# A change to a kernel

A Trainium2 kernel in raw Bass. Each change is traced through the code before it is run; then its result is given, and at the end why.

## The inputs

From the reference program:

~~~python
D_MODEL = 1024
BATCH = 1
SEQ = 128
DEPTH = 1
DEC_BATCH = 1
DEC_SEQ = 256
PAST_LEN = 128
GRID_W = 64
D_CONV = 512
CONV_W = 3
N_GLA_HEADS = 4
HEAD_DK = 128
HEAD_DV = 128
D_GLA_K = N_GLA_HEADS * HEAD_DK
D_GLA_V = N_GLA_HEADS * HEAD_DV
GLA_RANK = 16
GLA_GATE_NORM = 16.0
GLA_CHUNK = 64
N_EXPERTS = 64
TOP_K = 8
D_EXPERT = 256
D_SHARED = 256
ROUTED_SCALE = 2.5
EPS = 1e-6
SPLIT_SIZES = (D_CONV, D_CONV, D_CONV, D_GLA_K, D_GLA_K, D_GLA_V, D_GLA_V, GLA_RANK, GLA_RANK, D_MODEL, D_MODEL)
D_IN_PROJ = sum(SPLIT_SIZES)
kernel_name = "hybrid_diffusion_conv_gla_moe_step"
_drawn_inputs = setup_inputs
def setup_inputs(seed: int = 0) -> dict:
    key = jax.random.key(seed)
    ks = jax.random.split(key, 32)
    nrm = lambda i, shape, s: jax.random.normal(ks[i], shape, jnp.float32) * s
    L = DEPTH
    return {
        "x_prompt": nrm(0, (BATCH, SEQ, D_MODEL), 1.0),
        "x_sample": nrm(1, (DEC_BATCH, DEC_SEQ, D_MODEL), 1.0),
        "state_gla": nrm(2, (DEC_BATCH, DEPTH, 2, N_GLA_HEADS, HEAD_DK, HEAD_DV), 0.5),
        "c": nrm(3, (DEC_BATCH, D_MODEL), 1.0),
        "c_ctx": nrm(4, (D_MODEL,), 1.0),
        "w_mod": nrm(5, (L, D_MODEL, 6 * D_MODEL), 0.5 * D_MODEL ** -0.5),
        "b_mod": nrm(6, (L, 6 * D_MODEL), 0.02),
        "norm1_w": 1.0 + nrm(7, (L, D_MODEL), 0.02),
        "w_in": nrm(8, (L, D_MODEL, D_IN_PROJ), D_MODEL ** -0.5),
        "conv_w": nrm(9, (L, CONV_W, D_CONV), CONV_W ** -0.5),
        "conv_b": nrm(10, (L, D_CONV), 0.02),
        "w_decay": nrm(11, (L, 2, GLA_RANK, D_GLA_K), GLA_RANK ** -0.5),
        "b_decay": nrm(12, (L, 2, D_GLA_K), 0.1),
        "gla_norm_w": 1.0 + nrm(13, (L, N_GLA_HEADS, HEAD_DV), 0.02),
        "w_br_conv": nrm(14, (L, D_CONV, D_MODEL), D_CONV ** -0.5),
        "w_br_gla": nrm(15, (L, D_GLA_V, D_MODEL), D_GLA_V ** -0.5),
        "w_out": nrm(16, (L, D_MODEL, D_MODEL), D_MODEL ** -0.5),
        "norm2_w": 1.0 + nrm(17, (L, D_MODEL), 0.02),
        "w_router": nrm(18, (L, D_MODEL, N_EXPERTS), D_MODEL ** -0.5),
        "b_router": nrm(19, (L, N_EXPERTS), 0.01),
        "w_gate_e": nrm(20, (L, N_EXPERTS, D_MODEL, D_EXPERT), D_MODEL ** -0.5),
        "w_up_e": nrm(21, (L, N_EXPERTS, D_MODEL, D_EXPERT), D_MODEL ** -0.5),
        "w_down_e": nrm(22, (L, N_EXPERTS, D_EXPERT, D_MODEL), D_EXPERT ** -0.5),
        "w_gate_s": nrm(23, (L, D_MODEL, D_SHARED), D_MODEL ** -0.5),
        "w_up_s": nrm(24, (L, D_MODEL, D_SHARED), D_MODEL ** -0.5),
        "w_down_s": nrm(25, (L, D_SHARED, D_MODEL), D_SHARED ** -0.5),
        "final_norm_w": 1.0 + nrm(26, (D_MODEL,), 0.02),
    }
def setup_inputs(seed=0):
    import zlib
    import numpy as np
    out = dict(_drawn_inputs(seed))
    spreads = {}
    factors = {'state_gla': 7.984,
     'conv_b': 21.588,
     'gla_norm_w': 17.115,
     'final_norm_w': 21.423,
     'norm2_w': 4.194}
    for name, (base, spread) in spreads.items():
        noise = np.random.default_rng([zlib.crc32(name.encode()), seed]).standard_normal(out[name].shape)
        drawn = base * np.exp(spread * noise) if base else spread * noise
        out[name] = __import__('jax').numpy.asarray(drawn.astype(out[name].dtype))
    for name, factor in factors.items():
        out[name] = (out[name] * factor).astype(out[name].dtype)
    return out
~~~

## The kernel

This version passes the check below. Parts that the changes do not touch are left out, as marked.

~~~python
from contextlib import ExitStack
import concourse.bass as bass
from concourse import mybir
F32 = mybir.dt.float32
BF16 = mybir.dt.bfloat16
I32 = mybir.dt.int32
U8 = mybir.dt.uint8
ALU = mybir.AluOpType
ACT = mybir.ActivationFunctionType
AX = mybir.AxisListType
P = 128
D = 1024
KT = D // P
# ... lines 14 to 16 left out
NT = TOK // P
# ... lines 18 to 20 left out
DC = 512
CT = DC // P
# ... lines 23 to 46 left out
    n = len(big) + len(pairs)
    return [big.pop(0) if -(-i * BIG // n) < -(-(i + 1) * BIG // n) else pairs.pop(0) for i in range(n)]
QUADS = plan_quads()
NQ = len(QUADS)
NARROW = NE - (MIDDLE - BIG)
# ... lines 52 to 65 stand in the diff
def plan_jobs():
    jobs = [("mod", 0), ("modT",), ("cols",)]
    jobs += [("xT", k) for k in range(KT)]
    jobs += [("lr",)] + [("z", d, h) for d in range(2) for h in range(NH)]
    for name in ("u", "gc", "gb", "k", "q"):
        jobs += [(name, c) for c in range(CT)]
    jobs += [("v", t) for t in range(NT)]
    jobs += [("go", c) for c in range(CT)]
    jobs += [("kt", d, h) for d in range(2) for h in range(NH)]
    for h in range(NH):
        jobs += [("sc", d, h) for d in range(2)]
        jobs += [("up", d, h, i) for d in range(2) for i in range(2)]
        jobs += [("o", h)]
        if h:
# ... lines 80 to 87 stand in the diff
    for n in range(KT):
        jobs += [("mc", n), ("mg", n)]
    for t in range(NT):
        jobs += [("out", i, t) for i in range(2)]
        if t:
            jobs += [("hT", t - 1, i) for i in range(2)] + [("r", t - 1)]
    jobs += [("sgu", 0)] + [("hT", NT - 1, i) for i in range(2)] + [("r", NT - 1)]
    jobs += [("cnt",), ("pos",)]
    jobs += [("order",), ("sgu", 1), ("sgu", 2), ("ranks",)]
    jobs += [("shT", t) for t in range(NT)]
    jobs += [("sy", t, i) for t in range(NT) for i in range(2)]
    return jobs
def program(nc, x_prompt, x_sample, state_gla, c, c_ctx, w_mod, b_mod, norm1_w, w_in, conv_w, conv_b,
            w_decay, b_decay, gla_norm_w, w_br_conv, w_br_gla, w_out, norm2_w, w_router, b_router,
            w_gate_e, w_up_e, w_down_e, w_gate_s, w_up_s, w_down_s, final_norm_w,
            y_prompt, y_sample, new_state):
# ... lines 104 to 111 stand in the diff
        def sem(name):
            return ctx.enter_context(nc.semaphore(name))
        SIZE = 53200
        arena = ctx.enter_context(nc.sbuf_tensor("arena", [P, SIZE], F32))
        banks = [ctx.enter_context(nc.psum_tensor(f"bank{i}", [P, 512], F32)) for i in range(8)]
# ... lines 117 to 138 left out
        u_sb = at(a_mix, CT, TOK)
        gated_u = at(a_mix + 1536, CT, conv_rows)
        gb_sb = at(a_mix + 1536 + CT * conv_rows, CT, TOK)
# ... lines 142 to 146 left out
        y_conv = at(a_conv, CT, TOK)
# ... lines 148 to 185 left out
        x1 = at(a_cum, NT, D)
        a_h2 = take(3072)
        qry_f = at(a_h2, 2, NH, TOK)
        norm2_rows = at(a_h2, 512)
# ... lines 190 to 208 left out
        x_g = [at(a, D) for a in (a_x, a_x + D)]
# ... lines 210 to 224 left out
        scond = at(take(16), 2, KT)
# ... lines 226 to 246 left out
        before = arena[:, take(64):top[0]].bitcast(BF16)
# ... lines 248 to 253 left out
        sem_names = ("shared_in chosen_ready perm_ready order_ready vals_ready tokens_ready moe_done norm_w_in rows_in routed_ready final_sq final_sqrt final_ready ssil_ready state_done out_done zeroed scale_ready norm2_in small_in x_in state_in wd_in lr_in mod_b_in router_in x_again_in "
                     "act_chain dve_chain pool_chain mod_unit_used "
# ... lines 256 to 259 left out
        S = {n: sem(n) for n in sem_names}
        unit_in = [sem(f"unit_in{i}") for i in range(UNITS)]
        bank_full = [sem(f"bank_full{i}") for i in range(8)]
        bank_free = [sem(f"bank_free{i}") for i in range(8)]
        def bank(job):
# ... lines 265 to 270 stand in the diff
            ins.then_inc(bank_free[bank_of[job]], 1)
        w_in0, w_mod0 = w_in[0], w_mod[0]
        w_in_col = {"u": C_U, "gb": C_GB, "gc": C_GC, "q": C_Q, "k": C_K, "v": C_V, "go": C_GO,
                    "gbc": C_GBC, "gbg": C_GBG}
        def last_job(u):
            if u[0] == "mod":
                return ("mod", u[1])
# ... lines 278 to 284 left out
        def unit_source(u):
            if u[0] == "mod":
# ... lines 287 to 294 left out
        def unit_view(u):
            n = unit_at[u]
            v = ring[:, n % UNITS, :]
            if u[0] == "mod":
                return v
            if u[0] in ("wbc", "wbg"):
                return v.rearrange("p (k n) -> p k n", k=4)
            return v.rearrange("p (k n) -> p k n", k=KT)
        rows_all = arena[:, 0:NT * TOPK * D].rearrange("p (t k d) -> p t k d", t=NT, k=TOPK)
        rows_in_sem = [sem(f"rows_in{t}") for t in range(NT)]
        ex_names = ("picked onehot_done tab_done rows_ready rows_seen xtr_done xT_a xT_b gu_done sil_done act_done "
                    "actp_done actT_done y_done y_a y_b").split()
        X = []
        for n in range(2):
# ... lines 309 to 311 left out
            X.append(d)
        spill_ready = sem("spill_ready")
        experts = [(i, rank) for i, quad in enumerate(QUADS) for rank, off, width in quad]
        slot_of = {rank: j % NXS for j, (i, rank) in enumerate(experts)}
        turn_at = {rank: j // NXS + 1 for j, (i, rank) in enumerate(experts)}
# ... lines 317 to 321 left out
        def load_expert(eng, x, e, u):
            for n, w in enumerate((w_gate_e, w_up_e)):
# ... lines 324 to 327 left out
        def spill(eng, body):
            eng.wait_ge(S["tokens_ready"], 1)
            most = eng.value_load(most_i[0:1, 0:1], min_val=0, max_val=TOK)
            for c in range(TOK // ROWS):
                with eng.If(most > ROWS * c):
                    body(eng, X[1], c)
# ... lines 334 to 348 left out
        def gather_rows(pool, x, g, b):
            pool.sem_inc(x["rows_seen"], 1)
            pool.indirect_dma_start(out=x_g[b], out_offset=None, in_=h2_dram,
# ... lines 352 to 359 left out
        def rows_to_features(pe, b):
            for k in range(KT):
                ins = pe.transpose(banks[k // 4][:, P * (k % 4):P * (k % 4) + P], x_g[b][:, P * k:P * k + P], ident)
# ... lines 363 to 365 left out
        def features_b(act):
            return act.activation(x_T[:, 4:8, :], banks[1].rearrange("p (k s) -> p k s", s=P), ACT.Copy)
# ... lines 368 to 399 left out
        def sp_experts(sp, x):
            sp.wait_ge(S["order_ready"], 1)
            for j, (i, rank) in enumerate(experts):
                e = sp.value_load(order_i[0:1, rank:rank + 1], min_val=0, max_val=NE - 1)
                if j == 4:
                    full(sp, ("sy", NT - 1, 1))
# ... lines 406 to 412 stand in the diff
            pool.wait_ge(S["order_ready"], 1)
            pool.wait_ge(S["vals_ready"], 1)
            def prepare(i):
                if i >= 2:
                    pool.wait_ge(x["tab_done"], i - 1)
                for s, (rank, off, width) in enumerate(QUADS[i]):
                    e = pool.value_load(order_i[0:1, rank:rank + 1], min_val=0, max_val=NE - 1)
                    ins = pick(pool, i % 2, s, e)
                ins.then_inc(x["picked"], 1)
            def gather(i):
                if i >= 2:
                    pool.wait_ge(x["xtr_done"], i - 1)
                pool.wait_ge(x["rows_ready"], i + 1)
                gather_rows(pool, x, i % 4, i % 2)
            def scatter(i):
                pool.wait_ge(x["y_a"], i + 1)
                pool.wait_ge(x["y_b"], i + 1)
# ... lines 430 to 435 stand in the diff
            for i in range(NQ):
                if i:
                    scatter(i - 1)
                if i + 2 < NQ:
                    prepare(i + 2)
                    gather(i + 2)
            scatter(NQ - 1)
            for b in range(2):
                pool.wait_ge(x["scattered"][b], 16 * (NQ // 2))
            spill(pool, pool_spill)
# ... lines 446 to 451 stand in the diff
                for s, (rank, off, width) in enumerate(QUADS[i]):
# ... lines 453 to 466 stand in the diff
                    pe.wait_ge(x["w_gu"][slot_of[rank]], 32 * turn_at[rank])
                pe.wait_ge(x["xT_a"], i + 1)
                pe.wait_ge(x["xT_b"], i + 1)
                if i >= 2:
                    pe.wait_ge(x["act_done"], i - 1)
                gate_up(pe, banks[2 + i % 2], parts).then_inc(x["gu_done"], 1)
                if i + 2 < NQ:
                    look_up(i + 2)
                pe.wait_ge(x["act_done"], i + 1)
                if i:
                    pe.wait_ge(x["actT_done"], i)
                act_to_features(pe).then_inc(x["actp_done"], 1)
                if i + 1 < NQ:
                    transpose_x(i + 1)
                for rank, off, width in quad:
                    pe.wait_ge(x["w_dn"][slot_of[rank]], 16 * turn_at[rank])
                pe.wait_ge(x["actT_done"], i + 1)
                if i:
# ... lines 485 to 497 stand in the diff
                    act.wait_ge(x["actp_done"], i)
                silu(act, banks[2 + i % 2]).then_inc(x["sil_done"], 1)
                act.wait_ge(x["actp_done"], i + 1)
                if i:
# ... lines 502 to 508 stand in the diff
                    act.wait_ge(x["scattered"][i % 2], 16 * (i // 2))
                weighted_b(act, i % 2, i % 4).then_inc(x["y_b"], 1)
        def dve_experts(dve, x):
            def one_hot(i):
                dve.wait_ge(x["picked"], i + 1)
                if i >= 2:
                    dve.wait_ge(x["tab_done"], i - 1)
                for s, (rank, off, width) in enumerate(QUADS[i]):
                    ins = mark(dve, i % 2, s, off, width)
                ins.then_inc(x["onehot_done"], 1)
            def numbers(i):
                dve.wait_ge(x["tab_done"], i + 1)
                if i >= 4:
                    dve.wait_ge(x["scattered"][i % 2], 16 * (i // 2 - 1))
                row_numbers(dve, i % 4).then_inc(x["rows_ready"], 1)
            def x_half(i):
                dve.wait_ge(x["xtr_done"], i + 1)
# ... lines 526 to 536 stand in the diff
                dve.wait_ge(x["sil_done"], i + 1)
                silu_product(dve, banks[2 + i % 2]).then_inc(x["act_done"], 1)
                if i + 2 < NQ:
                    numbers(i + 2)
                if i + 1 < NQ:
                    x_half(i + 1)
                dve.wait_ge(x["y_done"], i + 1)
                if i >= 2:
                    dve.wait_ge(x["scattered"][i % 2], 16 * (i // 2))
                weighted_a(dve, i % 2, i % 4).then_inc(x["y_a"], 1)
# ... lines 547 to 566 left out
        def pe_spill(pe, x, c):
# ... lines 568 to 571 left out
            with pe.Fori(0, NE) as e:
# ... lines 573 to 576 left out
                rows_to_features(pe, 0).then_inc(x["xtr_done"], 1)
                pe.wait_ge(x["xT_a"], n + 1)
                pe.wait_ge(x["xT_b"], n + 1)
                pe.wait_ge(x["w_gu"][0], 32 * n + 32)
                gate_up(pe, banks[2], whole).then_inc(x["gu_done"], 1)
# ... lines 582 to 586 left out
        def act_spill(act, x, c):
            with act.Fori(0, NE) as e:
                n = e + NE * c
                act.wait_ge(x["xtr_done"], n + 1)
                features_b(act).then_inc(x["xT_b"], 1)
                act.wait_ge(x["gu_done"], n + 1)
# ... lines 593 to 597 left out
        def dve_spill(dve, x, c):
# ... lines 599 to 606 left out
            with dve.Fori(0, NE) as e:
# ... lines 608 to 612 left out
                dve.wait_ge(x["xtr_done"], n + 1)
# ... lines 614 to 618 left out
        def vector_part_a(dve, link):
# ... lines 620 to 623 left out
            link(dve.memset(at(a_mix + 1536, CT * conv_rows), 0.0))
# ... lines 625 to 640 left out
            link(dve.tensor_reduce(eye32, ident.rearrange("p (q r) -> p r q", r=32), AX.X, ALU.add))
# ... lines 642 to 644 left out
            def mod_bias(g):
                job = ("mod", g)
                full(dve, job)
                for q in range(4):
                    r = slice(32 * q, 32 * q + 2)
                    ins = dve.tensor_tensor(mod_rows[r, g, :], bank(job)[r, :], mod_rows[r, g, :], ALU.add)
                free(ins, job)
                drained(dve, job)
            mod_bias(0)
# ... lines 654 to 660 left out
            drained(dve, job)
# ... lines 662 to 665 left out
            drained(dve, job)
# ... lines 667 to 670 left out
            for k in range(0, KT, 2):
                job = ("xT", k)
                full(dve, job)
                for s, (a, b) in enumerate(((0, CTX), (CTX, TOK))):
# ... lines 675 to 686 left out
            drained(dve, ("z", 1, NH - 1))
# ... lines 688 to 714 left out
            for n in range(CT):
                job = ("gc", n)
                full(dve, job)
                drained(dve, ("u", n))
# ... lines 719 to 724 left out
                drained(dve, job)
            for n in range(CT):
# ... lines 727 to 733 left out
                                                  in1=conv_acc[:, 0:w], op0=ALU.mult, op1=ALU.add))
                drained(dve, ("gb", n))
                ctx_row, lat_rows = rows_of(conv_acc)
                dve.tensor_tensor(y_conv[:, n, 0:CTX], ctx_row, gb_sb[:, n, 0:CTX], ALU.mult)
# ... lines 738 to 749 stand in the diff
                full(dve, job)
                ins = dve.tensor_scalar(rms_o[:, h, :], bank(job)[:, 0:TOK], 1.0 / P, EPS, ALU.mult, ALU.add)
                free(ins, job)
                drained(dve, job)
            for h in range(NH):
# ... lines 755 to 760 left out
                for d in range(2):
# ... lines 762 to 772 left out
                    for n in (3, 4):
                        job = ("up", d, h, scan[n] % 2)
                        free(step(states[:, w, n - 1, :], states[:, w, n - 2, :], n), job)
                        drained(dve, job)
# ... lines 777 to 779 left out
                drained(dve, ("go", h))
# ... lines 781 to 783 left out
                drained(dve, job)
                if h:
                    norms(h - 1)
            dve.sem_inc(S["state_done"], 1)
            norms(NH - 1)
            dve.sem_inc(S["ro_ready"], 1)
            dve.wait_ge(S["sqrt_ready"], 1)
# ... lines 791 to 798 stand in the diff
                link(dve.scalar_tensor_tensor(out=mod_rows[r, 2, :], in0=mod_rows[r, 2, :], scalar=1.0,
                                              in1=norm2_rows[r, :], op0=ALU.add, op1=ALU.mult))
            dve.sem_inc(S["mod_ready"], 1)
            for n in range(KT):
                job = ("mc", n)
                full(dve, job)
                drained(dve, ("gbc", n))
# ... lines 806 to 809 left out
                drained(dve, ("gbg", n))
                ins = dve.tensor_tensor(g_gla[:, n, :], bank(job)[:, 0:TOK], g_gla[:, n, :], ALU.mult)
                free(ins, job)
                drained(dve, job)
                link(dve.tensor_tensor(merged[:, n, :], merged[:, n, :], g_gla[:, n, :], ALU.add))
            dve.sem_inc(S["merged_ready"], 1)
            dve.wait_ge(S["x_again_in"], 32)
            def residual(t):
                for i in range(2):
                    job = ("out", i, t)
                    full(dve, job)
                    drained(dve, ("bg1", SEQ_OF[t], i))
# ... lines 822 to 827 left out
                    drained(dve, job)
                    dve.tensor_tensor(x1[:, t, part], x1[:, t, part], tmp[:, n % 2, :], ALU.add).then_inc(S["x1_ready"], 1)
            def second_norm(t):
# ... lines 831 to 835 left out
                for i in range(2):
                    drained(dve, ("ba", SEQ_OF[t], i))
                    drained(dve, ("bb", SEQ_OF[t], i))
                link(dve.scalar_tensor_tensor(out=x1n, in0=x1[:, t, :], scalar=stat2[:, 11 + t:12 + t],
# ... lines 840 to 848 left out
            def choose(t):
                drained(dve, ("r", t))
# ... lines 851 to 868 left out
        def vector_part_b(dve, link):
            link(dve.tensor_tensor(scores, scores, chosen, ALU.mult))
            link(dve.tensor_reduce(weight_sum, scores, AX.X, ALU.add))
            link(dve.reciprocal(weight_sum, weight_sum))
            full(dve, ("cnt",))
            link(dve.scalar_tensor_tensor(out=key_row[0:NE, :], in0=bank(("cnt",))[0:NE, 0:NE], scalar=float(NE),
                                          in1=iota1[0:NE, 0:NE], op0=ALU.mult, op1=ALU.subtract))
            link(dve.scalar_tensor_tensor(out=key_col[0:NE, :], in0=bank(("cnt",))[0:NE, NE:NE + 1], scalar=float(NE),
# ... lines 877 to 879 left out
            link(dve.tensor_reduce(rank_col[0:NE, :], above[0:NE, :], AX.X, ALU.add))
# ... lines 881 to 884 left out
            free(dve.tensor_copy(count_row, bank(("cnt",))[:, 0:NE]), ("cnt",))
# ... lines 886 to 894 left out
            drained(dve, job)
# ... lines 896 to 900 left out
            for t in range(NT):
                dve.tensor_scalar(vals[:, t, :, 1], ones[:, 0:NE], tok_far[:, 0, t:t + 1], None, ALU.mult)
                dve.tensor_scalar(vals[:, t, :, 2], rank[:, t, :], tok_far[:, 1, t:t + 1], None, ALU.add)
            link(dve.scalar_tensor_tensor(out=vals[:, :, :, 3], in0=scores, scalar=ROUTED_SCALE,
# ... lines 905 to 917 stand in the diff
            link(dve.tensor_scalar(room, bank(job)[:, 0:NE], float(NARROW), 32.0, ALU.is_lt, ALU.mult))
            link(dve.tensor_tensor(count_row, count_row, room, ALU.subtract))
            for edge in (MIDDLE, BIG):
                ins = dve.tensor_scalar(above, bank(job)[:, 0:NE], float(edge), 32.0, ALU.is_lt, ALU.mult)
                if edge == BIG:
                    free(ins, job)
                    drained(dve, job)
# ... lines 925 to 929 left out
            link(dve.tensor_reduce(most_f, count_row, AX.X, ALU.max))
            link(dve.tensor_scalar(most_f, most_f, -32.0, 0.0, ALU.add, ALU.max))
            link(dve.tensor_copy(most_i, most_f))
            dve.sem_inc(S["tokens_ready"], 1)
            for t in range(NT):
# ... lines 935 to 943 stand in the diff
                r = rows_all[:, t]
                link(dve.tensor_tensor(r[:, 0:4, :], r[:, 0:4, :], r[:, 4:8, :], ALU.add))
                link(dve.tensor_tensor(r[:, 0:2, :], r[:, 0:2, :], r[:, 2:4, :], ALU.add))
                link(dve.tensor_tensor(r[:, 0, :], r[:, 0, :], r[:, 1, :], ALU.add))
                link(dve.tensor_tensor(r[:, 0, :], r[:, 0, :], y_shared[:, t, :], ALU.add))
                link(dve.tensor_tensor(r[:, 0, :], r[:, 0, :], g2_rows[:, SEQ_OF[t], :], ALU.mult))
                link(dve.tensor_tensor(x1[:, t, :], x1[:, t, :], r[:, 0, :], ALU.add))
# ... lines 951 to 957 left out
                dve.scalar_tensor_tensor(out=x1[:, t, :], in0=x1[:, t, :], scalar=stat[:, t + 3:t + 4], in1=last_w,
# ... lines 959 to 961 left out
        def _(sp):
            for n, u in enumerate(units):
                if n >= UNITS:
                    old = units[n - UNITS]
                    if old[0] == "mod" and old[2] < KT - 1:
                        sp.wait_ge(S["mod_unit_used"], (KT - 1) * old[1] + old[2] + 1)
                    else:
                        full(sp, last_job(old))
                sp.dma_start(unit_view(u), unit_source(u)).then_inc(unit_in[n % UNITS], 16)
            sp.wait_ge(S["merged_ready"], 1)
            for n, w in enumerate((w_gate_s, w_up_s)):
# ... lines 973 to 980 left out
            sp_experts(sp, X[0])
# ... lines 982 to 986 left out
            for t in range(NT):
                sp.wait_ge(S["final_ready"], t + 1)
                dst = y_prompt[0] if t == 0 else y_sample[0, P * (t - 1):P * t, :]
                sp.dma_start(dst, x1[:, t, :]).then_inc(S["out_done"], 16)
            sp.wait_ge(S["out_done"], 16 * 4)
        @block.gpsimd
        def _(pool):
            count = [0]
            def link(ins):
                count[0] += 1
                ins.then_inc(S["pool_chain"], 1)
                pool.wait_ge(S["pool_chain"], count[0])
# ... lines 999 to 1015 left out
            link(pool.iota(iota_i, pattern=[[1, P]], base=1, channel_multiplier=0))
            link(pool.iota(part_i, pattern=[[0, 1]], base=0, channel_multiplier=1))
            link(pool.memset(ones_b, 1.0))
            link(pool.memset(before, 1.0))
# ... lines 1020 to 1029 stand in the diff
            def link(ins):
                count[0] += 1
                ins.then_inc(S["act_chain"], 1)
                act.wait_ge(S["act_chain"], count[0])
            act.dma_start(scond[:, 0, :], c_ctx.rearrange("(p k) -> p k", k=KT)).then_inc(S["small_in"], 16)
            act.dma_start(scond[:, 1, :], c.rearrange("b (p k) -> (b p) k", k=KT)).then_inc(S["small_in"], 16)
            act.dma_start(xn[:, 0, :], x_prompt[0]).then_inc(S["x_in"], 16)
            act.dma_start(xn[:, 1:3, :], x_sample[0].rearrange("(t p) d -> p t d", p=P)).then_inc(S["x_in"], 16)
            loads = [(0, norm1_w[0], 8), (8, norm2_w[0], 8), (28, conv_b[0], 4)]
# ... lines 1039 to 1045 left out
            link(act.activation(scond, scond, ACT.Silu))
# ... lines 1047 to 1074 left out
            for n in range(CT):
                full(act, ("u", n))
                free(act.activation(u_sb[:, n, :], bank(("u", n))[:, 0:TOK], ACT.Copy), ("u", n))
            drained(act, ("z", 1, NH - 1))
# ... lines 1079 to 1084 left out
            for n in range(CT):
                full(act, ("gb", n))
                free(act.activation(gb_sb[:, n, :], bank(("gb", n))[:, 0:TOK], ACT.Copy), ("gb", n))
# ... lines 1088 to 1093 left out
            for name, dst, scale in (("k", kT, 1.0), ("q", qT, float(P) ** -0.5)):
                for n in range(CT):
# ... lines 1096 to 1100 left out
            for n in range(CT):
                full(act, ("go", n))
                free(act.activation(y_gla[:, n, :], bank(("go", n))[:, 0:TOK], ACT.Silu), ("go", n))
# ... lines 1104 to 1106 left out
                    free(act.activation(k_tail[:, d, h, :], bank(("kt", d, h))[:, 0:TOK], ACT.Copy), ("kt", d, h))
            for h in range(NH):
                full(act, ("o", h))
                if h >= 2:
                    act.wait_ge(bank_full[bank_of[("ss", h - 2)]], turn_of[("ss", h - 2)] + 1)
# ... lines 1112 to 1129 stand in the diff
                    free(act.activation(g1_rows[:, s, 512 * i:512 * i + 512], bank(("bg1", s, i))[:, :], ACT.Copy),
                         ("bg1", s, i))
            act.wait_ge(S["out_done"], 16)
            for name, dst in (("bg2", g2_rows), ("ba", scale2_rows), ("bb", shift2_rows)):
                for s in range(2):
# ... lines 1135 to 1138 left out
            def second_norm(t):
                act.wait_ge(S["x1_ready"], 2 * t + 2)
                link(act.activation(junk, x1[:, t, :], ACT.Square, accum_out=stat[:, 8 + t:9 + t]))
# ... lines 1142 to 1161 left out
            features(1, 1)
            second_norm(2)
            router_scores(1)
            features(2, 1)
            router_scores(2)
# ... lines 1167 to 1172 stand in the diff
                    job = ("sy", t, i)
                    full(act, job)
                    free(act.activation(y_shared[:, t, 512 * i:512 * i + 512], bank(job)[:, :], ACT.Copy), job)
            act_experts(act, X[0])
            act.dma_start(last_w, final_norm_w.unsqueeze(0).to_broadcast([P, D])).then_inc(S["norm_w_in"], 16)
            spill(act, act_spill)
            for t in range(NT):
                act.wait_ge(S["routed_ready"], 2 * t + 1)
                act.activation(y_shared[:, t, :], x1[:, t, :], ACT.Square, accum_out=stat2[:, t:t + 1])\
# ... lines 1182 to 1185 left out
        def _(pe):
            used = [0]
            def arrived(u):
                n = unit_at[u]
                pe.wait_ge(unit_in[n % UNITS], 16 * (n // UNITS + 1))
            def start(job):
                if turn_of[job]:
                    pe.wait_ge(bank_free[bank_of[job]], turn_of[job])
# ... lines 1194 to 1212 stand in the diff
                    ps = start(job)
                    arrived(u)
                    w = unit_view(u)
                    for k in range(KT):
# ... lines 1217 to 1224 stand in the diff
            ps = start(job)
            for b in range(4):
                ins = pe.transpose(ps[:, P * b:P * b + P], mod_rows[:, 0, P * b:P * b + P], ident)
            finish(ins, job)
# ... lines 1229 to 1231 left out
            finish(pe.transpose(ps[:, 0:44], rows_in[0:44, :], ident[0:44, 0:44]), job)
            pe.wait_ge(S["xn_ready"], 1)
            for k in range(KT):
# ... lines 1235 to 1238 left out
                finish(ins, job)
# ... lines 1240 to 1242 left out
            for k in range(KT):
                drained(pe, ("xT", k))
                ins = pe.matmul(ps[0:32, 0:TOK], lrw[:, k, :], hT[:, k, :], start=(k == 0), stop=(k == KT - 1))
            finish(ins, job)
            drained(pe, ("lr",))
            pe.wait_ge(S["wd_in"], 32)
            for d in range(2):
                for h in range(NH):
                    job = ("z", d, h)
                    ps = start(job)
                    finish(pe.matmul(ps[:, 0:TOK], wd[0:32, d, P * h:P * h + P], lrT[0:32, :], start=True, stop=True), job)
            for name in ("u", "gc", "gb", "k", "q"):
                project(name, CT)
            for t in range(NT):
                job = ("v", t)
                ps = start(job)
                for i in range(2):
                    arrived(("v", i))
                    w = unit_view(("v", i))
                    for k in range(KT):
# ... lines 1263 to 1268 stand in the diff
                    job = ("kt", d, h)
                    ps = start(job)
                    pe.wait_ge(S["fac_ready"], 4 * d + 1)
                    for t in range(NT):
                        ins = pe.transpose(ps[:, P * t:P * t + P], tail_f[:, d, h, P * t:P * t + P], ident)
                    finish(ins, job)
            pe.wait_ge(S["fac_ready"], 8)
            pe.wait_ge(S["state_in"], 16)
            drained(pe, ("v", NT - 1))
            def sums(h):
# ... lines 1279 to 1281 left out
                finish(pe.matmul(ps[:, 0:TOK], ones, squares[:, h % 2, :], start=True, stop=True), job)
            for h in range(NH):
                for d in range(2):
# ... lines 1285 to 1289 left out
                    finish(ins, job)
                for d in range(2):
                    drained(pe, ("kt", d, h))
                    for i in range(2):
# ... lines 1294 to 1300 left out
                        finish(ins, job)
                job = ("o", h)
                ps = start(job)
                for d in range(2):
                    drained(pe, ("sc", d, h))
                    for t in range(NT):
                        pe.matmul(ps[:, P * t:P * t + P], v_sb[:, t, P * h:P * h + P],
                                  masked[:, h % 2, d, P * t:P * t + P],
                                  start=(d == 0 and t == 0), stop=False, skip_group_check=True)
                for d in range(2):
                    for i in range(2):
                        drained(pe, ("up", d, h, i))
# ... lines 1313 to 1316 left out
                    for n, (ch, st) in enumerate(starts):
                        ins = pe.matmul(ps[:, CHUNK * ch:CHUNK * ch + CHUNK], st,
                                        cum[:, d, h, CHUNK * ch:CHUNK * ch + CHUNK],
                                        start=False, stop=(d == 1 and n == 4), skip_group_check=True)
                finish(ins, job)
                if h:
                    sums(h - 1)
# ... lines 1324 to 1331 stand in the diff
                    job = ("bg1", s, i)
                    ps = start(job)
                    finish(pe.matmul(ps[:, :], sel[32 * i:32 * i + 2, s, :], mod_rows[32 * i:32 * i + 2, 1, :],
                                     start=True, stop=True), job)
            for name, off, part in (("bg2", 64, 2), ("ba", 0, 2), ("bb", 64, 1)):
                for s in range(2):
                    for i in range(2):
# ... lines 1339 to 1341 left out
                        finish(pe.matmul(ps[:, :], sel[r, s, :], mod_rows[r, part, :], start=True, stop=True), job)
            pe.wait_ge(S["gla_ready"], 1)
            for n in range(KT):
                for name, y in (("c", y_conv), ("g", y_gla)):
                    job, u = ("m" + name, n), ("wb" + name, n // 4)
                    ps = start(job)
                    arrived(u)
                    w = unit_view(u)
                    for k in range(CT):
                        ins = pe.matmul(ps[:, 0:TOK], w[:, k, P * (n % 4):P * (n % 4) + P], y[:, k, :],
                                        start=(k == 0), stop=(k == CT - 1))
                    finish(ins, job)
            pe.wait_ge(S["merged_ready"], 1)
            def project_out(t):
                for i in range(2):
                    job = ("out", i, t)
                    ps = start(job)
                    for j in range(2):
                        u = ("wo", 2 * i + j)
                        arrived(u)
                        w = unit_view(u)
# ... lines 1363 to 1365 left out
                    finish(ins, job)
            def to_features(t):
                pe.wait_ge(S["h2_ready"], t + 1)
                for i in range(2):
# ... lines 1370 to 1373 left out
                    finish(ins, job)
            def route(t):
                for i in range(2):
                    drained(pe, ("hT", t, i))
# ... lines 1378 to 1382 left out
                finish(ins, job)
            def shared_gate_up(t):
                job = ("sgu", t)
# ... lines 1386 to 1389 left out
                finish(ins, job)
# ... lines 1391 to 1400 left out
            job = ("cnt",)
# ... lines 1402 to 1406 left out
            finish(ins, job)
# ... lines 1408 to 1411 left out
                    pe.matmul(ps[:, NE * t:NE * t + NE], ones_b, chosen_b[:, u, :], start=(u == 0), stop=False)
                ins = pe.matmul(ps[:, NE * t:NE * t + NE], before, chosen_b[:, t, :], start=(t == 0), stop=True)
            finish(ins, job)
            job = ("order",)
# ... lines 1416 to 1422 stand in the diff
            pe.wait_ge(S["perm_ready"], 2)
            finish(pe.matmul(ps[:, 0:NE], ones[0:NE, :], below[0:NE, :], start=True, stop=True), job)
            for t in range(NT):
                job = ("shT", t)
                ps = start(job)
                pe.wait_ge(S["ssil_ready"], NT + t + 1)
# ... lines 1429 to 1434 stand in the diff
                    job = ("sy", t, i)
                    ps = start(job)
                    for k in range(2):
# ... lines 1438 to 1446 stand in the diff
            count = [0]
            def link(ins):
                count[0] += 1
                ins.then_inc(S["dve_chain"], 1)
                dve.wait_ge(S["dve_chain"], count[0])
            vector_part_a(dve, link)
            vector_part_b(dve, link)
_INS = ["x_prompt", "x_sample", "state_gla", "c", "c_ctx", "w_mod", "b_mod", "norm1_w", "w_in", "conv_w", "conv_b",
        "w_decay", "b_decay", "gla_norm_w", "w_br_conv", "w_br_gla", "w_out", "norm2_w", "w_router", "b_router",
        "w_gate_e", "w_up_e", "w_down_e", "w_gate_s", "w_up_s", "w_down_s", "final_norm_w"]
_OUTS = [((1, CTX, D), "float32"), ((1, LAT, D), "float32"), ((1, 1, 2, NH, P, P), "float32")]
def kernel(**inputs):
# ... lines 1459 to 1468 left out
    for i, (shape, dtype) in enumerate(_OUTS):
# ... lines 1470 to 1474 left out
~~~

## The check

Each version is built for the chip and then run in the instruction-level simulator with its race detector on. The run must end, and the outputs must be finite and agree with the reference within bounds. A version can fail by a data race, a semaphore race, a deadlock, NaN or inf, wrong values, a read of memory that it has not written, or a refusal by the build. The simulator fills memory that was never written with NaN and refuses most reads of bytes that still belong to an earlier tile.

## Change 1, to the kernel above

~~~diff
--- before.py
+++ after.py
@@ -52,14 +52,18 @@
 SCAN = {0: [0, 1, 2, 3, 4, 5], 1: [1, 0, 5, 4, 3, 2]}
 LAST = {0: CHUNK - 1, 1: 0}
 MID = {0: CHUNK // 2 - 1, 1: CHUNK // 2}
+def mods_after(unit):
+    places = [("u", 0), ("u", 1), ("gc", 0), ("gc", 1), ("gc", 1), ("gb", 0), ("gb", 1), ("gb", 1),
+              ("k", 0), ("k", 1), ("k", 1), ("q", 0), ("q", 1), ("q", 1), ("v", 1), ("v", 1)]
+    return [("mod", 1 + n // KT, n % KT) for n, place in enumerate(places) if place == unit]
 def plan_units():
     units = [("mod", 0, k) for k in range(KT)]
     for name in ("u", "gc", "gb", "k", "q", "v", "go"):
-        units += [(name, i) for i in range(2)]
+        for i in range(2):
+            units += [(name, i)]
+            units += mods_after((name, i))
     for name in ("gbc", "gbg"):
         units += [(name, i) for i in range(4)]
-    for g in (1, 2):
-        units += [("mod", g, k) for k in range(KT)]
     units += [("wbc", 0), ("wbg", 0), ("wbc", 1), ("wbg", 1)]
     units += [("wo", i) for i in range(4)]
     return units
@@ -80,8 +84,6 @@
             jobs += [("ss", h - 1)]
     jobs += [("ss", NH - 1)]
     jobs += [("gbc", n) for n in range(KT)] + [("gbg", n) for n in range(KT)]
-    for g in (1, 2):
-        jobs += [("mod", g)]
     jobs += [("bg1", s, i) for s in range(2) for i in range(2)]
     for name in ("bg2", "ba", "bb"):
         jobs += [(name, s, i) for s in range(2) for i in range(2)]
@@ -104,8 +106,13 @@
     units = plan_units()
     unit_at = {u: n for n, u in enumerate(units)}
     jobs = plan_jobs()
-    bank_of = {j: n % 8 for n, j in enumerate(jobs)}
-    turn_of = {j: n // 8 for n, j in enumerate(jobs)}
+    bank_of, turn_of = {("mod", 1): 6, ("mod", 2): 7}, {("mod", 1): 0, ("mod", 2): 0}
+    taken = [0] * 6 + [1] * 2
+    early, late = jobs.index(("go", CT - 1)) + 1, jobs.index(("cnt",))
+    for n, j in enumerate(jobs):
+        bank_of[j] = n % 6 if n < early else (n - early) % 8 if n < late else 2 + (n - late) % 5
+        turn_of[j] = taken[bank_of[j]]
+        taken[bank_of[j]] += 1
     h2_dram = nc.dram_tensor("h2_rows", [TOK, D], F32).ap()
     rows_dram = nc.dram_tensor("expert_rows", [TOK * TOPK, D], F32).ap()
     with ExitStack() as ctx:
@@ -265,6 +272,8 @@
             return banks[bank_of[job]]
         def full(eng, job):
             eng.wait_ge(bank_full[bank_of[job]], turn_of[job] + 1)
+        def last_in(b):
+            return [j for j in jobs if bank_of[j] == b][-1]
         def drained(eng, job):
             eng.wait_ge(bank_free[bank_of[job]], turn_of[job] + 1)
         def free(ins, job):
@@ -406,7 +415,7 @@
                 if j >= NXS:
                     sp.wait_ge(x["y_done"], experts[j - NXS][0] + 1)
                 load_expert(sp, x, e, j % NXS)
-        def pool_experts(pool):
+        def pool_experts(pool, link):
             x = X[0]
             bound["gather"] = pool.to_reg(TOK - 1)
             bound["scatter"] = pool.to_reg(TOK * TOPK - 1)
@@ -430,6 +439,8 @@
                 scatter_rows(pool, x, i % 4, i % 2)
             prepare(0)
             prepare(1)
+            link(pool.memset(x_g[0], 0.0))
+            link(pool.memset(x_g[1], 0.0))
             pool.wait_ge(S["h2_out"], 16 * NT)
             gather(0)
             gather(1)
@@ -446,6 +457,8 @@
             pool.sem_inc(S["moe_done"], 1)
         def pe_experts(pe, x):
             def look_up(i):
+                if i == 0:
+                    drained(pe, last_in(7))
                 pe.wait_ge(x["onehot_done"], i + 1)
                 if i:
                     pe.wait_ge(x["rows_ready"], i)
@@ -453,14 +466,16 @@
                     ins = table(pe, i % 2, s, off, width)
                 ins.then_inc(x["tab_done"], 1)
             def transpose_x(i):
+                if i == 0:
+                    drained(pe, last_in(0))
+                    drained(pe, last_in(1))
                 pe.wait_ge(x["gathered"][i % 2], 16 * (i // 2 + 1))
                 if i:
                     pe.wait_ge(x["xT_a"], i)
                     pe.wait_ge(x["xT_b"], i)
                 rows_to_features(pe, i % 2).then_inc(x["xtr_done"], 1)
-            look_up(0)
-            look_up(1)
-            transpose_x(0)
+            return look_up, transpose_x
+        def pe_loop(pe, x, look_up, transpose_x):
             for i, quad in enumerate(QUADS):
                 parts = [(off, width, slot_of[rank]) for off, width, rank in tiles(quad)]
                 for rank, off, width in quad:
@@ -485,13 +500,12 @@
                     pe.wait_ge(x["y_a"], i)
                     pe.wait_ge(x["y_b"], i)
                 down(pe, parts).then_inc(x["y_done"], 1)
+        def act_x_half(act, x, i):
+            act.wait_ge(x["xtr_done"], i + 1)
+            if i:
+                act.wait_ge(x["gu_done"], i)
+            features_b(act).then_inc(x["xT_b"], 1)
         def act_experts(act, x):
-            def x_half(i):
-                act.wait_ge(x["xtr_done"], i + 1)
-                if i:
-                    act.wait_ge(x["gu_done"], i)
-                features_b(act).then_inc(x["xT_b"], 1)
-            x_half(0)
             for i in range(NQ):
                 act.wait_ge(x["gu_done"], i + 1)
                 if i:
@@ -502,7 +516,7 @@
                     act.wait_ge(x["y_done"], i)
                 act_features(act).then_inc(x["actT_done"], 1)
                 if i + 1 < NQ:
-                    x_half(i + 1)
+                    act_x_half(act, x, i + 1)
                 act.wait_ge(x["y_done"], i + 1)
                 act.wait_ge(x["rows_ready"], i + 1)
                 if i >= 2:
@@ -526,11 +540,8 @@
                 if i:
                     dve.wait_ge(x["gu_done"], i)
                 features_a(dve).then_inc(x["xT_a"], 1)
-            one_hot(0)
-            one_hot(1)
-            numbers(0)
-            numbers(1)
-            x_half(0)
+            return one_hot, numbers, x_half
+        def dve_loop(dve, x, one_hot, numbers, x_half):
             for i in range(NQ):
                 if i + 2 < NQ:
                     one_hot(i + 2)
@@ -738,12 +749,14 @@
                 link(dve.tensor_tensor(y_conv[:, n, CTX:TOK].rearrange("p (r t) -> p r t", t=GRID), lat_rows,
                                        gb_sb[:, n, CTX:TOK].rearrange("p (r t) -> p r t", t=GRID), ALU.mult))
             dve.sem_inc(S["conv_done"], 1)
+            mod_bias(1)
             for d in range(2):
                 for n, f in enumerate((tail_f, key_f, qry_f, cum)):
                     dve.wait_ge(S["exp_ready"], 4 * d + n + 1)
                     src, job = (kT, ("k", NH - 1)) if n < 2 else (qT, ("q", NH - 1))
                     drained(dve, job)
                     dve.tensor_tensor(f[:, d], f[:, d], src, ALU.mult).then_inc(S["fac_ready"], 1)
+            mod_bias(2)
             dve.wait_ge(S["state_in"], 16)
             def norms(h):
                 job = ("ss", h)
@@ -791,8 +804,6 @@
             link(dve.reciprocal(rms_o, rms_o))
             link(dve.tensor_tensor(y_gla, y_gla, rms_o, ALU.mult))
             dve.sem_inc(S["gla_ready"], 1)
-            mod_bias(1)
-            mod_bias(2)
             dve.wait_ge(S["norm2_in"], 16 * 4)
             for q in range(2):
                 r = slice(32 * q, 32 * q + 2)
@@ -905,13 +916,21 @@
                                           in1=weight_sum.unsqueeze(2).to_broadcast([P, NT, NE]),
                                           op0=ALU.mult, op1=ALU.mult))
             dve.sem_inc(S["vals_ready"], 1)
-            for t in range(NT):
+            one_hot, numbers, x_half = dve_experts(dve, X[0])
+            def shared_product(t):
                 job = ("sgu", t)
                 full(dve, job)
                 dve.wait_ge(S["ssil_ready"], t + 1)
                 ins = dve.tensor_tensor(act_h[:, t, :], act_h[:, t, :], bank(job)[:, DE:2 * DE], ALU.mult)
                 free(ins, job)
                 drained(dve, job)
+            shared_product(0)
+            one_hot(0)
+            one_hot(1)
+            shared_product(1)
+            numbers(0)
+            numbers(1)
+            shared_product(2)
             dve.sem_inc(S["ssil_ready"], NT)
             job = ("ranks",)
             full(dve, job)
@@ -935,9 +954,10 @@
                 job = ("shT", t)
                 full(dve, job)
                 free(dve.tensor_copy(actT_h[:, t, :], bank(job)[:, 0:DE]), job)
+            x_half(0)
             for job in jobs[-6:]:
                 drained(dve, job)
-            dve_experts(dve, X[0])
+            dve_loop(dve, X[0], one_hot, numbers, x_half)
             spill(dve, dve_spill)
             for t in range(NT):
                 dve.wait_ge(rows_in_sem[t], 16)
@@ -1020,10 +1040,7 @@
             link(pool.affine_select(out=before, in_=before, compare_op=ALU.is_gt, fill=0.0, base=0,
                                     pattern=[[1, P]], channel_multiplier=-1))
             pool.sem_inc(S["consts"], 1)
-            pool.wait_ge(S["vals_ready"], 1)
-            link(pool.memset(x_g[0], 0.0))
-            link(pool.memset(x_g[1], 0.0))
-            pool_experts(pool)
+            pool_experts(pool, link)
         @block.scalar
         def _(act):
             count = [0]
@@ -1112,18 +1129,18 @@
                 act.activation(squares[:, h % 2, :], bank(("o", h))[:, 0:TOK], ACT.Square).then_inc(S["sq_ready"], 1)
             act.wait_ge(S["ro_ready"], 1)
             act.activation(rms_o, rms_o, ACT.Sqrt).then_inc(S["sqrt_ready"], 1)
+            act.dma_start(x1[:, 0, :], x_prompt[0]).then_inc(S["x_again_in"], 16)
+            act.dma_start(x1[:, 1:3, :], x_sample[0].rearrange("(t p) d -> p t d", p=P)).then_inc(S["x_again_in"], 16)
+            for q in range(2):
+                for s in range(2):
+                    r = 32 * q + s
+                    act.dma_start(norm2_rows[r:r + 1, :], norm2_w[:, 512 * q:512 * q + 512]).then_inc(S["norm2_in"], 16)
             act.wait_ge(S["state_done"], 1)
             act.dma_start(new_state[0, 0].rearrange("w h k v -> k (w h) v"), new_st).then_inc(S["out_done"], 16)
             for name, dst in (("gbc", g_conv), ("gbg", g_gla)):
                 for n in range(KT):
                     full(act, (name, n))
                     free(act.activation(dst[:, n, :], bank((name, n))[:, 0:TOK], ACT.Sigmoid), (name, n))
-            act.dma_start(x1[:, 0, :], x_prompt[0]).then_inc(S["x_again_in"], 16)
-            act.dma_start(x1[:, 1:3, :], x_sample[0].rearrange("(t p) d -> p t d", p=P)).then_inc(S["x_again_in"], 16)
-            for q in range(2):
-                for s in range(2):
-                    r = 32 * q + s
-                    act.dma_start(norm2_rows[r:r + 1, :], norm2_w[:, 512 * q:512 * q + 512]).then_inc(S["norm2_in"], 16)
             for s in range(2):
                 for i in range(2):
                     full(act, ("bg1", s, i))
@@ -1167,6 +1184,7 @@
             for t in range(NT):
                 full(act, ("sgu", t))
                 act.activation(act_h[:, t, :], bank(("sgu", t))[:, 0:DE], ACT.Silu).then_inc(S["ssil_ready"], 1)
+            act_x_half(act, X[0], 0)
             act.wait_ge(S["h2_out"], 16 * NT)
             for t in range(NT):
                 for i in range(2):
@@ -1194,19 +1212,17 @@
                 return bank(job)
             def finish(ins, job):
                 ins.then_inc(bank_full[bank_of[job]], 1)
-            def modulation(g):
-                job = ("mod", g)
-                ps = start(job)
-                for k in range(KT):
-                    u = ("mod", g, k)
-                    arrived(u)
-                    for q in range(4):
-                        ins = pe.matmul(ps[32 * q:32 * q + 2, :], scond[:, :, k], unit_view(u)[:, 512 * q:512 * q + 512],
-                                        start=(k == 0), stop=(k == KT - 1))
-                    if k == KT - 1:
-                        finish(ins, job)
-                    else:
-                        ins.then_inc(S["mod_unit_used"], 1)
+            def modulation(u):
+                job, k = ("mod", u[1]), u[2]
+                ps = bank(job) if k else start(job)
+                arrived(u)
+                for q in range(4):
+                    ins = pe.matmul(ps[32 * q:32 * q + 2, :], scond[:, :, k], unit_view(u)[:, 512 * q:512 * q + 512],
+                                    start=(k == 0), stop=(k == KT - 1), skip_group_check=True)
+                if k == KT - 1:
+                    finish(ins, job)
+                else:
+                    ins.then_inc(S["mod_unit_used"], 1)
             def project(name, ncols):
                 for n in range(ncols):
                     job, u = (name, n), (name, n // 2)
@@ -1217,8 +1233,12 @@
                         ins = pe.matmul(ps[:, 0:TOK], w[:, k, P * (n % 2):P * (n % 2) + P], hT[:, k, :],
                                         start=(k == 0), stop=(k == KT - 1))
                     finish(ins, job)
+                    if n % 2:
+                        for m in mods_after(u):
+                            modulation(m)
             pe.wait_ge(S["cond_ready"], 1)
-            modulation(0)
+            for k in range(KT):
+                modulation(("mod", 0, k))
             pe.wait_ge(S["consts"], 1)
             pe.wait_ge(S["mod_ready"], 1)
             job = ("modT",)
@@ -1263,6 +1283,9 @@
                         ins = pe.matmul(ps[:, 256 * i:256 * i + 256], hT[:, k, P * t:P * t + P], w[:, k, :],
                                         start=(k == 0), stop=(k == KT - 1))
                 finish(ins, job)
+            for i in range(2):
+                for m in mods_after(("v", i)):
+                    modulation(m)
             project("go", CT)
             for d in range(2):
                 for h in range(NH):
@@ -1324,8 +1347,6 @@
             sums(NH - 1)
             project("gbc", KT)
             project("gbg", KT)
-            for g in (1, 2):
-                modulation(g)
             pe.wait_ge(S["mod_ready"], 2)
             for s in range(2):
                 for i in range(2):
@@ -1416,7 +1437,10 @@
             ps = start(job)
             pe.wait_ge(S["perm_ready"], 1)
             finish(pe.matmul(ps[0:1, 0:NE], part_f[0:NE, :], perm[0:NE, :], start=True, stop=True), job)
+            look_up, transpose_x = pe_experts(pe, X[0])
             shared_gate_up(1)
+            look_up(0)
+            look_up(1)
             shared_gate_up(2)
             job = ("ranks",)
             ps = start(job)
@@ -1429,6 +1453,7 @@
                 for k in range(2):
                     ins = pe.transpose(ps[:, P * k:P * k + P], act_h[:, t, P * k:P * k + P], ident)
                 finish(ins, job)
+            transpose_x(0)
             for t in range(NT):
                 drained(pe, ("shT", t))
                 for i in range(2):
@@ -1438,9 +1463,9 @@
                         ins = pe.matmul(ps[:, :], actT_h[:, t, P * k:P * k + P],
                                         shared_w[:, 2, D * k + 512 * i:D * k + 512 * i + 512], start=(k == 0), stop=(k == 1))
                     finish(ins, job)
-            for job in jobs[-8:]:
+            for job in jobs[-5:]:
                 drained(pe, job)
-            pe_experts(pe, X[0])
+            pe_loop(pe, X[0], look_up, transpose_x)
             spill(pe, pe_spill)
         @block.vector
         def _(dve):
~~~

### Trace

1. Hunks, in order.
- `mods_after` and `plan_units`: 16 units `("mod", 1..2, k)` move between the u to v units of the ring.
- `plan_jobs`: jobs `("mod", 1)` and `("mod", 2)` leave the list.
- `bank_of`/`turn_of`: mod 1 and 2 get banks 6 and 7, turn 0. Early jobs use `n % 6`, middle jobs `(n - early) % 8`, late jobs `2 + (n - late) % 5`.
- `last_in(b)`: last listed job in a bank.
- Pool: memsets of `x_g` move after `prepare(1)`.
- PE, ACT and DVE experts: prologues become functions called earlier.
- `mod_bias(1)` and `mod_bias(2)` move before the scan.
- DVE: `shared_product`, `one_hot` and `numbers` interleave; `x_half(0)` comes earlier.
- ACT: the `x1` and `norm2_rows` loads move up; `act_x_half(0)` follows the Silu loop.
- PE: `modulation(u)` works per unit; `look_up` and `transpose_x(0)` come earlier; the final drain is `jobs[-5:]`.

2. Ring order. `mods_after(("u",0))` gives mod 1 k=0; `("gc",1)` gives k=3 and 4; `("gb",1)` gives k=6 and 7; `("v",1)` gives mod 2 k=6 and 7. PE calls `modulation` after each odd n of `project` and after all v jobs, so consumption follows load order. SP's wait `(KT - 1) * old[1] + old[2] + 1` for mod 1 k=0 is 8: seven increments come from mod 0 and one from this unit. Mod 2 k=6 waits for 21, which is 7·3. Each k=7 unit of mod 1 and mod 2 uses `full`, on bank 6 or 7 at 1. The counts agree.

3. Do mod 1 and mod 2 share a bank with other open groups? Early jobs use banks 0 to 5 only, and `taken` starts at 1 for banks 6 and 7, so the first middle job there waits `bank_free >= 1`, given by `mod_bias`. The eight matmuls of one bank are interleaved with other banks only, so `start=(k == 0)` clears no other group's bits.

4. Could moved `mod_bias(1)` hang? DVE reaches it after `conv_done`, which needed gb; PE issues mod 1 k=7 right after gb without waiting on it. `mod_bias(2)` follows the factors, which need q; mod 2 ends after v. The v jobs are freed outside the printed lines, but PE does not need DVE's later scan to get there. Closed.

5. Loads into `x1` and `norm2_rows`. `x1` sits on `a_cum`, and PE reads `cum` in the `o` matmuls. ACT now issues the load after `ro_ready`, which DVE raises after `norms(NH - 1)`, which waits for `ss` 3, which waits for the square of `o` 3. PE's reads are finished. `qry_f`, over `norm2_rows`, serves `sc`, which is masked before `o`. `state_done` precedes `norms(NH - 1)` on DVE too. No overlap is visible.

6. Middle banks, counted from `early`.
- `kt`: 8, offsets 0–7.
- Heads: 4·(2+4+1) + 3 + 1 = 32, up to 39.
- `gbc` and `gbg`: 16, up to 55.
- `bg1`: 4, up to 59; `bg2`, `ba`, `bb`: 12, up to 71.
- `mc`/`mg`: 16, up to 87.
- t=0: two `out`, 88–89. t=1: two `out`, two `hT`, one `r`, 90–94. t=2: the same, 95–99.
- `("sgu", 0)`: offset 100; `hT` of tile 2: 101 and 102; `r` 2: 103. `cnt` begins at 104.
So `("sgu", 0)` is in bank 100 % 8 = 4. `r` 2 is in bank 7.

7. Late banks: `cnt` 2, `pos` 3, `order` 4, `sgu` 1 in 5, `sgu` 2 in 6, `ranks` 2, `shT` 3, 4, 5, `sy` 6, 2, 3, 4, 5, 6. `order` is therefore the next tenant of bank 4 directly after `("sgu", 0)`. Before the change, `order` was six places after `sgu` 0 in an eight-bank rotation, in a different bank.

8. Who frees `("sgu", 0)`? The call is `free(ins, job)` in `shared_product(0)` on DVE, placed after `dve.sem_inc(S["vals_ready"], 1)`. PE's `order` runs `ps = start(job)`, which does `pe.wait_ge(bank_free[bank_of[job]], turn_of[job])`. Its turn is one above that of `sgu` 0, so PE stands there until `shared_product(0)` has completed.

9. Does DVE reach `shared_product(0)` without `order`? The lines that read bank `order` into `order_i` are left out, but their place can be bounded. GpSimd cannot touch PSUM, as the Trainium skill's PSUM page states, so the reader is ACT or DVE. ACT goes from `router_scores(2)` straight to the Silu loop over `sgu`, where `full(act, ("sgu", 1))` needs PE past `order`; then come `sy` and the experts, so no place for that read is visible there. In DVE a reader fits in the omitted stretches before `vals_ready`, or after `shared_product(2)`.

10. First case, reader before `vals_ready`: DVE waits on bank 4 full for `order`; PE waits on bank 4 free of `sgu` 0; the free comes later in DVE's own program. That is a cycle, PE to DVE to PE.

11. Second case, reader after `shared_product(2)`: `one_hot(0)` waits `picked >= 1`; Pool's `prepare(0)` follows `pool.wait_ge(S["order_ready"], 1)`; `order_ready` would come later on the DVE. DVE would then stall at `one_hot(0)`. Both placements hang.

12. Could the wait be met by another increment? `bank_free[4]` rises once per tenant, and `turn_of` counts tenants through `taken`, so all earlier tenants including `sgu` 0 must have freed. Every printed free is tied to its own job, so no spare count appears.

13. Remaining places. The prologue chain by itself is sound: `look_up(0)`, then `numbers(0)` gives `rows_ready` 1, then `look_up(1)`; `sgu` 1 is issued before `look_up(0)`. `transpose_x(0)` waits for `last_in(0)` and `last_in(1)`, and `gathered` implies `h2_out`. `jobs[-5:]` are the `sy` jobs in banks 2, 3, 4, 5 and 6, one each. The memsets of `x_g` still follow `vals_ready`. Aliases of `x_T` are left out.

14. Weighing. The stall at `order` needs no particular schedule, since the bank numbers are fixed when the program is built and PE executes in program order. It comes before any expert work where a hidden alias could matter. The forecast is a deadlock between PE's `start` of `order` and DVE.

Verdict before the run: it deadlocks (chance of passing: 6 in 100).

### Result

The version deadlocked.

~~~text
DeadlockException: Deadlock detected!
simulate(): machine quiescent with 9 timeline(s) still parked — deadlock:
  Core 0: PE waits for ACT, ACT waits for PE.
  The program has branches, so an instruction said to be still to come may never run.
  Core 0: PE is stuck at I-5066 (EventSemaphore, just before kernel.py:1439): bank_free4 (Sem171) is 20 and must be >= 21. ACT I-3271 (Activation, kernel.py:1193) would add 1, but comes 7 instructions after I-3258, where ACT is stuck; 3 more instructions would add to it.
  Core 0: ACT is stuck at I-3258 (Activation, kernel.py:1186): bank_full5 (Sem164) is 20 and must be >= 21. PE I-5076 (Matmult, kernel.py:1409) would add 1, but comes 9 instructions after I-5066, where PE is stuck; 2 more instructions would add to it.
  Core 0: DVE is stuck at I-8225 (TensorCopy, kernel.py:904): bank_full4 (Sem163) is 21 and must be >= 22. PE I-5067 (Matmult, kernel.py:1439) would add 1, but comes 1 instruction after I-5066, where PE is stuck; 2 more instructions would add to it.
  Core 0: SP is stuck at I-169 (TensorLoad, kernel.py:412): order_ready (Sem103) is 0 and must be >= 1. DVE I-8227 (EventSemaphore, just before kernel.py:909) would add 1, but comes 1 instruction after I-8225, where DVE is stuck.
  Core 0: PL is stuck at I-1386 (EventSemaphore, just before kernel.py:428): order_ready
~~~

## Trying a fix

Steps 8 and 10 found it: PE at I-5066 needs bank_free4 at 21, which shared_product(0) supplies after DVE's I-8225, itself waiting on bank_full4 for order. The late rotation set it off. Starting it at bank 5 keeps cnt, pos and order out of bank 4.

~~~diff
--- before.py
+++ after.py
@@ -111,5 +111,5 @@
     early, late = jobs.index(("go", CT - 1)) + 1, jobs.index(("cnt",))
     for n, j in enumerate(jobs):
-        bank_of[j] = n % 6 if n < early else (n - early) % 8 if n < late else 2 + (n - late) % 5
+        bank_of[j] = n % 6 if n < early else (n - early) % 8 if n < late else 2 + (n - late + 3) % 5
         turn_of[j] = taken[bank_of[j]]
         taken[bank_of[j]] += 1
~~~

Late banks become cnt 5, pos 6, order 2, sgu 1 and 2 in 3 and 4, ranks 5, shT 6, 2, 3, and sy 4, 5, 6, 2, 3, 4. Only sgu 2 waits for sgu 0, and DVE frees that without it. The last five sy still cover banks 2 to 6. The main risk is a second fault in the early expert prologue, such as an alias of x_T or x_g, which the deadlock hid. Chance of passing: 77 in 100.

The patched version passed the check.

The pass confirms that `order` now starts without the free of `sgu` 0, and that the deadlock hid no fault that the check can see; the patched version was not run on a chip. It cures the fault and keeps the whole change. `sgu` 2 now waits for `shared_product(0)`, where it had waited for `hT` of tile 2. Calling `shared_product(0)` at the head of `vector_part_b` is another likely place, untried.

## Why change 1 failed

A job that takes a PSUM bank waits for the free of the tenant before it, so the engine that owes that free may not first wait, directly or through another engine, for the new job. The rule comes from the counted waits in `start` and `full`. Before the change, `order` followed `hT` of tile 1 in its bank, drained long before. A chip would hang as well: the Trainium skill's page on hangs lists unsatisfiable semaphore waits as a cause.

The trace in hindsight. The forecast was right, with the right cause. Steps 6 to 8 found both tenants of bank 4, and step 10 closed the cycle. Step 9 could not see the read of order, as its line is left out; the message's TensorCopy on `bank_full4` places it before `vals_ready`, so step 10's case is real and step 11's did not arise. The message's first line pairs PE with ACT because the increment that it names, at kernel.py:1193, is a later `sy` job's free of bank 4; the one that PE lacks first is DVE's for `sgu` 0. Step 3 is false in a count: "The eight matmuls of one bank". `modulation` issues four matmuls per unit over eight units, so 32; the conclusion that only these write banks 6 and 7 early stands. Step 5's readers of `cum` and `qry_f` rest partly on left-out lines; the patched version's pass shows no fault there.

To carry over. When jobs are remapped to PSUM banks with counted free waits, find each job's previous tenant in its new bank and check that the engine freeing it does not, earlier in its own program, wait for the new job, directly or through another engine.
